# A change to a kernel

A Trainium2 kernel in raw Bass. Each change is traced through the code before it is run; then its result is given, and at the end why.

## The inputs

From the reference program:

~~~python
D_MODEL = 1024
BATCH = 1
SEQ = 512
DEPTH = 1
HEAD_DIM = 64
BRANCH_WIDTH = 8 * HEAD_DIM
RWKV_HEADS = BRANCH_WIDTH // HEAD_DIM
RWKV_WIDTH = BRANCH_WIDTH
RWKV_W_LORA = 64
RWKV_A_LORA = 64
RWKV_G_LORA = 128
RWKV_LN_EPS = 64e-5
NSA_HEADS = BRANCH_WIDTH // HEAD_DIM
NSA_KV_GROUPS = 2
NSA_WIDTH = BRANCH_WIDTH
NSA_KV_WIDTH = NSA_KV_GROUPS * HEAD_DIM
CMP_STRIDE = 16
CMP_LEN = 2 * CMP_STRIDE
CMP_HIDDEN = 256
SEL_BLOCK = 64
SEL_TOPK = 16
SEL_OVERLAP_W = (1.0, 2.0, 2.0, 2.0, 1.0)
SEL_FORCE_SCORE = 1e4
NSA_WINDOW = 512
Q_BLOCK = 128
SWA_HEADS = BRANCH_WIDTH // HEAD_DIM
SWA_KV_HEADS = 2
SWA_WIDTH = BRANCH_WIDTH
SWA_KV_WIDTH = SWA_KV_HEADS * HEAD_DIM
SWA_WINDOW = 128
REL_BUCKETS = 32
REL_MAX_DIST = 1024
FFN_HIDDEN = ((8 * D_MODEL + 3 * 256 - 1) // (3 * 256)) * 256
N_BRANCHES = 3
NORM_EPS = 1e-6
NEG_INF = -1e30
RWKV_COLS = 3 * RWKV_WIDTH + RWKV_W_LORA + RWKV_A_LORA + RWKV_G_LORA
NSA_COLS = NSA_WIDTH + 6 * NSA_KV_WIDTH + 3 * NSA_HEADS
~~~

The reference program's inputs, by name, type and shape:

~~~text
x: float32 [1, 512, 1024]
norm_pre_mix: float32 [1, 1024]
norm_post_mix: float32 [1, 1024]
norm_pre_ffn: float32 [1, 1024]
norm_post_ffn: float32 [1, 1024]
w_in: float32 [1, 1024, 6936]
rwkv_mu: float32 [1, 1792]
rwkv_w0: float32 [1, 512]
rwkv_w2: float32 [1, 64, 512]
rwkv_a0: float32 [1, 512]
rwkv_a2: float32 [1, 64, 512]
rwkv_g2: float32 [1, 128, 512]
rwkv_k_k: float32 [1, 512]
rwkv_k_a: float32 [1, 512]
rwkv_r_k: float32 [1, 8, 64]
rwkv_ln_w: float32 [1, 512]
rwkv_ln_b: float32 [1, 512]
nsa_pe_k: float32 [1, 32, 64]
nsa_pe_v: float32 [1, 32, 64]
nsa_ck_w1: float32 [1, 2048, 256]
nsa_ck_w2: float32 [1, 256, 64]
nsa_cv_w1: float32 [1, 2048, 256]
nsa_cv_w2: float32 [1, 256, 64]
swa_sinks: float32 [1, 8]
rel_bias: float32 [32, 16]
w_branch: float32 [1, 3, 512, 1024]
w_out: float32 [1, 1024, 1024]
ffn_w_gate: float32 [1, 1024, 2816]
ffn_w_up: float32 [1, 1024, 2816]
ffn_w_down: float32 [1, 2816, 1024]
~~~

## The kernel

This version passes the check below. Parts that the changes do not touch are left out, as marked.

~~~python
import numpy as np
import concourse.bass as bass
from concourse import mybir
F32 = mybir.dt.float32
F32R = mybir.dt.float32r
ALU = mybir.AluOpType
ACT = mybir.ActivationFunctionType
AX = mybir.AxisListType
T, D, P = 512, 1024, 128
HD, NH = 64, 8
BW = NH * HD
KC = D // P
# ... lines 13 to 19 left out
C = 64
# ... lines 21 to 26 left out
for _name, _n in (("g_pre_mix", 8), ("g_post_mix", 8), ("g_pre_ffn", 8), ("g_post_ffn", 8), ("mu", 14), ("w0", 4),
# ... lines 28 to 30 left out
NPAR1 = _row
NPAR2 = 64
PAR["pe"] = NPAR1
CON = {}
_col = 0
for _name, _n in (("ident", 128), ("bones", 128), ("ones", 128), ("maskG", 128), ("maskA", C), ("m1", C),
# ... lines 37 to 41 left out
def constants():
    con = np.zeros((P, NCON + 4 * P), np.float32)
    s, t = np.arange(P)[:, None], np.arange(P)[None, :]
    put = lambda name, x: con.__setitem__((slice(None), slice(CON[name], CON[name] + x.shape[1])), x)
    put("ident", s == t)
# ... lines 47 to 53 left out
    for name, sizes in (("m1", (1,)), ("m6", (2, 4)), ("m24", (8, 16)), ("m32", (32,))):
        put(name, sum(joins[m] for m in sizes))
# ... lines 56 to 81 left out
GS = 2
_gates = [("gate", _i, 0, 8) for _i in list(range(3 * GS, 3 * KC)) + list(range(3 * GS))]
JOBS += _gates[:3 * (KC - GS)]
GC0 = len(JOBS)
JOBS += _gates[3 * (KC - GS):]
MERGE0 = len(JOBS)
for _d in range(KC):
# ... lines 89 to 91 left out
for _n in range(KC):
# ... lines 93 to 96 left out
    JOBS.append(("ffu", _f, 0, 8))
DN0 = len(JOBS)
NPAIR = NF // 2
ND = 3 * NPAIR
for _n in range(ND):
    JOBS.append(("down", _n, 0, 8))
# ... lines 103 to 109 stand in the diff
LOADS = [2 if (j[0] in ("nsa", "swa") and j[1] < 4) or (j[0] == "branch" and j[1] % 3) else 1 for j in JOBS]
HOME = {OUT0 + 2: NSPL, OUT0 + 3: NSPL + 1, OUT0 + 4: NSPL + 2, OUT0 + 5: NSPL + 3, FF0: NSPL, FF0 + 1: NSPL + 1}
FREE = {OUT0 + 2: OUT0, OUT0 + 3: OUT0, OUT0 + 4: OUT0, OUT0 + 5: OUT0, OUT0 + 6: OUT0 + 1, OUT0 + 7: OUT0 + 2,
        FF0: OUT0 + 3, FF0 + 1: OUT0 + 4, FF0 + 2: FF0, FF0 + 3: FF0}
RAW1 = NRAW + 2
def down_slot(r):
    q = r % RAW1 if r < 2 * NPAIR else (r - 2 * NPAIR) % NRAW
    return (DN0 + q) % NRAW if q < NRAW else q
def down_loaded(r):
    s = down_slot(r)
    before = sum(LOADS[m] for m in range(s, DN0, NRAW)) if s < NRAW else 0
    if s >= NRAW:
        return 32 * sum(down_slot(m) == s for m in range(r + 1))
    return 16 * (before + sum(down_slot(m) == s for m in range(r + 1)))
# ... lines 124 to 154 left out
def group_of(n):
    return sum(not is_cmp(m) for m in range(n))
# ... lines 157 to 167 left out
def loaded_value(n):
    return 16 * sum(LOADS[m] for m in range(n % NRAW, n + 1, NRAW))
# ... lines 170 to 175 left out
STEPS = []
# ... lines 177 to 191 left out
FILL += [_ends[-1] - sum(FILL)]
DONE = []
_k = 0
for _f in FILL:
    _k += _f
    DONE.append(NS0 + int(np.sum(_ends <= _k)))
# ... lines 198 to 200 left out
ATT_JOB = NS0 + int(np.sum(_ends - 8 < FILLED[PT_ATT - 1] + 8))
# ... lines 202 to 210 left out
def build(nc, x, w_in, w_branch, w_out, w_gate, w_up, w_down, w2, a2, g2, ck1, ck2, cv1, cv2, sinks, rel_bias,
# ... lines 212 to 222 left out
    CONP = per.take("CONP", [P, NCONP])
    PARC = per.take("PARC", [P, NPAR1 + NPAR2])
# ... lines 225 to 233 left out
    HHI = per.take("HHI", [P, KC, T], F32R)
    HLO = per.take("HLO", [P, KC, T], F32R)
# ... lines 236 to 262 left out
    XTOK0 = at("XTOK0", 76, [P, 4, D])
    PRAW = at("PRAW", 52, [P, 2, P])
# ... lines 265 to 311 left out
    MHI = at("MHI", 0, [P, KC, T], F32R)
    MLO = at("MLO", 72, [P, KC, T], F32R)
# ... lines 314 to 359 left out
    ident, bones, ones = CONP[:, 0:128], CONP[:, 128:256], CONP[:, 256:384]
# ... lines 361 to 363 left out
    def par(name, i):
        return PARC[:, PAR[name] + i:PAR[name] + i + 1]
    bias_rows = nc.dram_tensor("bias_rows", (8, 1024), F32, kind="Internal").ap()
    x1_rows = nc.dram_tensor("x1_rows", (T, D), F32, kind="Internal").ap()
    spilled = nc.dram_tensor("spilled", (len(SPILLED), P, T), F32, kind="Internal").ap()
    def stage(n):
        e = SPILLED.index(n)
        return SQ[:, e % NSTAGE, :]
# ... lines 372 to 377 stand in the diff
    def out_bank(t, dh):
        return psum[(2, 3, 4, 5, 0, 1, 6, 7)[4 * dh + t]]
    P1, P5, P7, P6 = psum[4:6], psum[6:8], psum[0:2], psum[2:4]
    def down_raw(r):
        s = down_slot(r)
        return WRAW[:, s, :, :].rearrange("p k n -> p (k n)").rearrange("p (h n) -> p h n", h=2) if s < NRAW else RAWX[:, s - NRAW, :, :]
# ... lines 384 to 403 left out
    Q11, QX, QZ, QV = (psum[b][:, 0:256] for b in (4, 5, 6, 7))
    def x1_block(h, k):
        return psum[(2, 3, 0, 1, 2, 3, 4, 6)[4 * h + k // 2]][:, 256 * (k % 2):256 * (k % 2) + 256]
    def split_of(n):
        s = slot_of(n)
        if s < NSPL:
            return WHI[:, s, :, :], WLO[:, s, :, :]
        if s < NSPL + 4:
            return XWHI[:, s - NSPL, :, :], XWLO[:, s - NSPL, :, :]
        return CHI[:, :, :], CLO[:, :, :]
    sem = lambda name: nc.alloc_semaphore(name)
    con_in, x_in, par_in, wsmall_in, hot_in = sem("con_in"), [sem(f"x_in{t}") for t in range(4)], sem("par_in"), sem("wsmall_in"), sem("hot_in")
# ... lines 416 to 419 left out
    w_hi, w_lo, dense_done, dense_evac = sem("w_hi"), sem("w_lo"), sem("dense_done"), sem("dense_evac")
    prow_T, prow_ok, rel_mm, rel_ok, rel_tbl = sem("prow_T"), sem("prow_ok"), sem("rel_mm"), sem("rel_ok"), sem("rel_tbl")
    rel_in = sem("rel_in")
    xT_done, xsq_ok, xlo_ok, xsum_ok = sem("xT_done"), sem("xsq_ok"), sem("xlo_ok"), sem("xsum_ok")
    xhigh_ok = sem("xhigh_ok")
# ... lines 425 to 462 left out
    def job_sources(n):
        kind, i, part, _ = JOBS[n]
        every, full = slice(0, P), slice(0, {"cmp": CH, "out": T}.get(kind, P))
        if kind in ("nsa", "swa") and i < 4:
            c = (NSA0 if kind == "nsa" else SWA0) + HD * i
            return [(every, slice(0, HD), chunked(w_in, c, HD)), (every, slice(HD, P), chunked(w_in, c + 4 * HD, HD))]
# ... lines 469 to 480 left out
        if kind == "branch":
            heads = w_branch[i % 3].rearrange("(g j d) n -> g d j n", g=2, d=HD)
            return [(slice(HD * g, HD * g + HD), full, heads[g][:, :, P * (i // 3):P * (i // 3) + P]) for g in range(2)]
# ... lines 484 to 498 left out
    class Chain:
        def __init__(self, eng, name):
            self.eng, self.sem, self.n = eng, nc.alloc_semaphore(name), 0
# ... lines 502 to 507 left out
        def settle(self):
            self.eng.wait_ge(self.sem, self.n)
    selt = con[0:64, CON["selT"]:CON["selT"] + 4 * P].rearrange("h (m p) -> h m p", m=4)
    block = nc.Block()
    with block:
        @block.sync
# ... lines 514 to 523 stand in the diff
                    sp.dma_start(SNK, bass.AP(sinks.tensor, 0, [[0, P], [1, NH]])).then_inc(hot_in, 16)
                    sp.dma_start(MASK[:, :], con[:, NCONP:NCON]).then_inc(hot_in, 16)
                if n == 3:
                    sp.dma_start(SELT[0][:, :, :], selt).then_inc(selt_in, 16)
                    sp.dma_start(WA[0:64, :], w2).then_inc(wsmall_in, 16)
                    sp.dma_start(WA[64:128, :], a2).then_inc(wsmall_in, 16)
# ... lines 530 to 536 left out
                for d in range(GS, KC):
                    if n == MERGE0 + max(1, 3 * (d - 2)):
# ... lines 539 to 542 left out
                        at0, e0 = 3 * d % 15, 6 + 3 * (d - GS)
                        sp.dma_start(GATES[:, at0:at0 + 3, :], spilled[e0:e0 + 3].rearrange("b p t -> p b t"))\
                            .then_inc(gates_in[(d - GS) % 2], 16)
                if n >= NRAW:
                    sp.wait_ge(w_lo, n - NRAW + 1)
                for part, cols, src in job_sources(n):
                    sp.dma_start(raw_of(n)[part, :, cols], src).then_inc(w_loaded[n % NRAW], 16)
            sp.wait_ge(dense_done, OUT0)
# ... lines 551 to 553 left out
            for n in range(FF0, DN0):
# ... lines 555 to 557 left out
                else:
                    sp.wait_ge(w_lo, tile_low(n - NRAW))
                sp.dma_start(WRAW[:, n % NRAW, :, :], (wg, wu)[u % 2][:, :, P * (2 * i + u // 2):P * (2 * i + u // 2) + P])\
                    .then_inc(w_loaded[n % NRAW], 16)
            for r in range(2 * NPAIR):
                s, f = down_slot(r), r // 2 * 2
                if r < NRAW:
                    sp.wait_ge(w_lo, tile_low(DN0 - NRAW + r))
# ... lines 566 to 589 left out
            sp.wait_ge(dense_done, DN0 + 2 * NPAIR + 4)
            sp.wait_ge(x1_moved, 16)
            sp.dma_start(X1B[:, :, :], x1_rows.rearrange("(t p) d -> p t d", p=P)).then_inc(x1_moved, 16)
            for j, t in enumerate((2, 3, 0, 1)):
                for dh in range(2):
                    sp.wait_ge(fin_dve, 2 * j + dh + 1)
                    cols = slice(T * dh, T * dh + T)
# ... lines 597 to 600 left out
        def _(pool):
# ... lines 602 to 604 left out
            def lo_part(n, chunks):
                hi, lo = split_of(n)
                return pool.tensor_tensor(lo[:, 0:chunks, :], WRAW[:, n % NRAW, 0:chunks, :],
                                          hi[:, 0:chunks, :].bitcast(F32), ALU.subtract)
            def hi_part(n, k0, k1):
                return pool.tensor_copy(WHI[:, slot_of(n), k0:k1, :], WRAW[:, n % NRAW, k0:k1, :])
            def whole_tile(n):
                if n in POOL_HI:
                    pool.wait_ge(w_loaded[n % NRAW], loaded_value(n))
                    pool.wait_ge(dense_done, slot_free(n))
                    hi_part(n, 0, width_of(n)).then_inc(w_hi, 1)
                pool.wait_ge(w_hi, n + 1)
                lo_part(n, width_of(n)).then_inc(w_lo, 1)
# ... lines 618 to 620 left out
            def split_upto(count):
                while split["at"] < min(count, int(_ends[TAIL0 - NS0 - 1])):
                    n = NS0 + int(np.sum(_ends <= split["at"]))
                    k = 8 - (int(_ends[n - NS0]) - split["at"])
                    if k == 0:
                        pool.wait_ge(w_loaded[n % NRAW], loaded_value(n))
                        pool.wait_ge(dense_done, slot_free(n))
                    hi = hi_part(n, k, k + 2)
# ... lines 629 to 632 left out
                    else:
                        hi.then_inc(w_hi, 1)
                        pool.wait_ge(w_hi, n + 1)
                    lo = pool.tensor_tensor(WLO[:, slot_of(n), k:k + 2, :], WRAW[:, n % NRAW, k:k + 2, :],
                                            WHI[:, slot_of(n), k:k + 2, :].bitcast(F32), ALU.subtract)
                    if k == 6:
                        lo.then_inc(w_lo, 1)
# ... lines 640 to 646 left out
            def weigh(n):
# ... lines 648 to 654 left out
                for g in range(2):
                    for jj in range(len(j)):
                        u = len(j) * g + jj
                        at0 = head_cols(n, jj, kind == "swa").start
                        e, rd = EB[:, n % 3, g, at0:at0 + keys_of(n)], STAT[:, n % 4, 2, u:u + 1]
# ... lines 660 to 678 left out
            for u in range(4):
                if u == 2:
                    pool.wait_ge(xtok_in, 16)
                    for n in range(8):
                        t, cols = n // 2, slice(T * (n % 2), T * (n % 2) + T)
                        pool.wait_ge(ox_ok, n + 1)
                        pool.tensor_tensor(X1TOK[:, t, cols], OX[:, t % 2, cols], XTOK[:, t, cols], ALU.add).then_inc(x1_ok, 1)
                pool.wait_ge(w_hi, FF0 + u + 1)
                lo_part(FF0 + u, 8).then_inc(w_lo, 1)
            for item in HALVES:
                m = ITEM[item]
                hi, lo = item_slot(m)
                pool.wait_ge(w_hi, FF0 + 4 + m + 1)
                pool.tensor_tensor(lo, raw_half(item[1], item[2]), hi.bitcast(F32), ALU.subtract).then_inc(w_lo, 1)
        @block.scalar
        def _(act):
            act.dma_start(CONP[:, :], con[:, 0:NCONP]).then_inc(con_in, 16)
            act.dma_start(PRAW[0:NPAR1, 0, :], par1).then_inc(par_in, 16)
            act.dma_start(PRAW[0:NPAR2, 1, :], par2).then_inc(par_in, 16)
            act.wait_ge(eps_ok, 1)
            act.activation(MISC[:, 70:72], EPSC, ACT.Sqrt)
            def hi_part(n):
                act.wait_ge(w_loaded[n % NRAW], loaded_value(n))
                if slot_free(n):
                    act.wait_ge(dense_done, slot_free(n))
                if n in (2, TAIL0):
                    act.wait_ge(w_hi, n)
                act.activation(split_of(n)[0][:, 0:width_of(n), :], WRAW[:, n % NRAW, 0:width_of(n), :],
                               ACT.Copy).then_inc(w_hi, 1)
            def x_square(t):
                act.wait_ge(x_in[t], 16)
                act.activation(SQ[:, :, :].rearrange("p a t -> p (a t)"), XTOK0[:, t, :], ACT.Square,
# ... lines 711 to 722 stand in the diff
            def x_high(kv):
                act.wait_ge(xf_ok, 4 * kv + 4)
                act.activation(XHI[kv][:, :, :], XF[kv][:, :, :], ACT.Copy).then_inc(xhi_ok, 1)
            for n in range(2, NS0):
                hi_part(n)
# ... lines 728 to 730 left out
                if n == AT["rwkv", 4, 0]:
                    x_high(0)
# ... lines 733 to 738 left out
                if n == AT["rwkv", 8, 0]:
                    x_high(1)
# ... lines 741 to 751 left out
            for m in range(4):
                hi_part(NS0 + m)
                act.wait_ge(zmm_done, m + 1)
                act.activation(CUM[:, m, :], R[(2 * m) % 4][:, :], ACT.Sigmoid, bias=par("w0", m)).then_inc(sig_ok, 1)
                act.activation(AA[:, m, :], R[(2 * m + 1) % 4][:, :], ACT.Sigmoid, bias=par("a0", m)).then_inc(sig_ok, 1)
            act.wait_ge(mixed_ok, 14)
            act.activation(RW[:, 13, :], RW[:, 13, :], ACT.Sigmoid).then_inc(tanh_ok, 1)
            hi_part(NS0 + 4)
            act.wait_ge(zmm_done, 4)
            act.dma_start(WA[:, :], g2).then_inc(g2_in, 16)
            def chunk_exps(cp):
                at0 = slice(cp * P, (cp + 1) * P)
                act.activation(E1[:, :, :], CUM[:, :, at0], ACT.Exp).then_inc(exp_ok, 1)
                act.activation(E2[:, :, :], CUM[:, :, at0], ACT.Exp, scale=-1.0).then_inc(exp_ok, 1)
# ... lines 766 to 826 left out
            act.activation(HROOT[1], R[0][0:32, :], ACT.Sqrt, scale=1.0 / HD, bias=EPSC[0:32, 1:2]).then_inc(norm_std, 1)
# ... lines 828 to 832 left out
            act.activation(HT[:, :, :], HT[:, :, :], ACT.Tanh, scale=0.7978845608028654).then_inc(hg_t, 1)
            for m in range(4):
                act.wait_ge(gn_n, m + 1)
                act.activation(TMP[:, m, :], TMP[:, m, :], ACT.Identity, scale=par("ln_w", m),
                               bias=par("ln_b", m)).then_inc(gn_aff, 1)
# ... lines 838 to 923 left out
            act.wait_ge(dense_done, OUT0 + 4)
# ... lines 925 to 930 left out
            def out_stats(t):
                if t < 3:
                    act.wait_ge(out_t, t + 1)
                else:
                    act.wait_ge(dense_done, FF0)
# ... lines 936 to 945 left out
            def h2_high(h):
                act.wait_ge(x1T, 2 * h + 2)
                for k in range(KC):
                    act.activation(HHI[:, k, 256 * h:256 * h + 256], x1_block(h, k), ACT.Identity,
                                   scale=par("g_pre_ffn", k)).then_inc(h2hi_ok, 1)
# ... lines 951 to 961 left out
            act.activation(XRINV, XSS, ACT.Sqrt, scale=1.0 / D, bias=EPSC[:, 0:1]).then_inc(norm_std, 1)
# ... lines 963 to 971 left out
            def pair_high(r):
                act.wait_ge(t_ok, TK0 + r // 2 * 3 + r % 2 + 2)
                if r >= 4:
                    act.wait_ge(dense_done, DN0 + r - 3)
                elif r:
                    act.wait_ge(*((item_done, tile_done(DN0 - 2)) if r == 1 else (dense_done, DN0)))
                act.activation(down_split(r)[0], down_raw(r), ACT.Copy).then_inc(w_hi, 1)
            def keep_t2(i):
                if i == 0:
                    act.wait_ge(dense_done, DN0)
                act.activation(T2S[:, i, :], down_raw(2 * i + 1)[:, 0, :], ACT.Copy).then_inc(kept_ok, 1)
            def second_high(i):
                act.wait_ge(dense_done, DN0 + 2 * i + 2)
                act.wait_ge(sa_ok, 4 * i + 4)
                act.activation(A2HI[:, i, 0:3, :], SB[:, i, :, :], ACT.Copy).then_inc(s_hi, 1)
            def item_high(m):
                if IBEFORE[m] is not None:
                    act.wait_ge(item_done, IBEFORE[m] + 1)
                elif m < 4:
                    act.wait_ge(dense_done, FF0 + 2 + m // 2 + 1)
# ... lines 992 to 1002 left out
                act.activation(item_slot(m)[0], raw, ACT.Copy).then_inc(w_hi, 1)
# ... lines 1004 to 1068 left out
            def direct_high(i):
                r = 2 * NPAIR + i
                act.wait_ge(raw_sem(r), down_loaded(r))
                if i < 4:
                    act.wait_ge(dense_done, DN0 + r - 3)
                else:
                    act.wait_ge(dense_done, DN0 + 2 * NPAIR + i - 3)
                act.activation(down_split(r)[0], down_raw(r), ACT.Copy).then_inc(w_hi, 1)
            def sum_high(i):
# ... lines 1078 to 1082 left out
                act.activation(VWHI[:, i % NV, :], T2S[:, i, :], ACT.Copy).then_inc(w_hi, 1)
# ... lines 1084 to 1106 left out
            def row_std(t, bias, count):
                act.wait_ge(o_sq, 8 + count)
                act.wait_ge(o_bias, bias)
                act.activation(FSTD[:, t:t + 1], FSS[:, 4 + t:5 + t], ACT.Sqrt, scale=1.0 / D,
# ... lines 1111 to 1131 left out
        def _(dve):
# ... lines 1133 to 1135 left out
            def evac_rinv(n, dst):
                dve.wait_ge(dense_done, n + 1)
                return dve.tensor_tensor(dst, DB[group_of(n) % 2][:, :], RINV[:, :], ALU.mult)
            def evac(n):
# ... lines 1140 to 1143 left out
                if kind in ("nsa", "swa") and i < 4:
                    dst = NQ[:, i, :] if kind == "nsa" else stage(n)
                    dve.wait_ge(dense_done, n + 1)
                    ins = dve.scalar_tensor_tensor(out=dst, in0=DB[group_of(n) % 2][:, :], scalar=HD ** -0.5,
# ... lines 1148 to 1165 left out
            def compress_in(kv, quarter):
                dve.wait_ge(dense_evac, group_of(AT["nsa", 4 + kv, 0]) + 1)
                pe = PARC[:, PAR["pe"] + 32 * kv:PAR["pe"] + 32 * kv + 32].rearrange("p (j l) -> p j l", l=2)
                l, g = quarter // 2, quarter % 2
                p = slice(64 * g, 64 * g + 64)
# ... lines 1171 to 1174 left out
            def compress_low(kv):
                dve.wait_ge(xhi_ok, kv + 1)
                dve.tensor_tensor(XLO[kv][:, :, :], XF[kv][:, :, :], XHI[kv][:, :, :].bitcast(F32), ALU.subtract)\
# ... lines 1178 to 1182 left out
                    state["evac"] += 1
            dve.memset(EPSC[:, 0:1], EPS)
            dve.memset(EPSC[:, 1:2], LN_EPS).then_inc(eps_ok, 1)
            dve.wait_ge(con_in, 16)
            def x_square(t):
# ... lines 1188 to 1202 stand in the diff
            link(dve.reciprocal(XRINV, XRINV))
            for t in range(4):
                dve.tensor_scalar(DIAG[:, t, :], ident, XRINV[:, t:t + 1], None, ALU.mult).then_inc(diag_ok, 1)
            dve.wait_ge(norm_ss, 1)
            link(dve.tensor_copy(RINV[:, :], R[4][:, :]))
            dve.wait_ge(prow_T, 1)
            link(dve.memset(PSH[:, :, 0:1], 0.0))
            link(dve.tensor_scalar(OMU, PARC[:, PAR["mu"]:PAR["mu"] + 14], -1.0, 1.0, ALU.mult, ALU.add))
            def mixed(n, i):
                bank, cur = DB[group_of(n) % 2], PSH[:, i % 2, 1:T + 1]
                dve.wait_ge(dense_done, n + 1)
# ... lines 1214 to 1218 left out
                dve.scalar_tensor_tensor(out=RW[:, i, :], in0=PSH[:, i % 2, 0:T], scalar=par("mu", i), in1=RW[:, i, :],
                                         op0=ALU.mult, op1=ALU.add).then_inc(mixed_ok, 1)
            def inverse_split(v):
# ... lines 1222 to 1224 left out
                return dve.tensor_tensor(lo, HROOT[v], hi.bitcast(F32), ALU.subtract)
            def low_part(low, full, high):
                dve.tensor_tensor(low, full, high.bitcast(F32), ALU.subtract).then_inc(split_lo, 1)
            for n in range(NS0):
# ... lines 1229 to 1252 left out
                if i == 7:
                    dve.wait_ge(mixed_ok, 8)
                    for m in range(4):
                        dve.tensor_scalar(KK[:, m, :], RW[:, 4 + m, :], par("k_k", m), None, ALU.mult).then_inc(kk_raw, 1)
# ... lines 1257 to 1266 left out
            dve.wait_ge(dense_done, CMPS[-1] + 1)
            dve.tensor_copy(HG[:, :, :], R[4][0:2 * NCMP, :].rearrange("p (k n) -> p k n", k=2)).then_inc(cmp_read, 1)
            dve.wait_ge(hot_in, 48)
            for m in range(4):
# ... lines 1271 to 1275 left out
                do(dve.tensor_scalar(DSH[:, :], AA[:, m, :], 1.0, par("k_a", m), ALU.subtract, ALU.mult))
# ... lines 1277 to 1287 left out
            def scaled_bk(cp):
                at0 = slice(cp * P, (cp + 1) * P)
# ... lines 1290 to 1292 left out
                do(dve.tensor_tensor(BK[:, :, :, 0:C], two(AA[:, :, at0]), two(E2[:, :, :]), ALU.mult))
                do(dve.tensor_tensor(BK[:, :, :, C:P], two(RW[:, 4:8, at0]), two(E2[:, :, :]), ALU.mult))
# ... lines 1295 to 1299 left out
            for cp in range(4):
                pt = PT_CP[cp]
                s = slice(cp * P, (cp + 1) * P)
# ... lines 1303 to 1444 left out
            for b in (0, 2):
                dve.wait_ge(split_hi, 9 + b // 2)
                dve.tensor_tensor(KLO[b][:, :], NQ[:, 6 + b, :], KHI[b][:, :].bitcast(F32), ALU.subtract).then_inc(split_lo, 1)
            def queries_low(i):
                tokens = slice(i * P, (i + 1) * P)
                dve.wait_ge(split_hi, 10 + i)
                dve.tensor_tensor(QLO[:, :, tokens], NQ[:, 0:4, tokens], QHI[:, :, tokens].bitcast(F32),
                                  ALU.subtract).then_inc(split_lo, 1)
# ... lines 1453 to 1467 left out
            def sink_low(i):
                tokens = slice(i * P, (i + 1) * P)
                dve.wait_ge(split_hi, 14 + i)
                if i == 0:
                    dve.tensor_tensor(WKLO[:, :], SWQ[:, 4, :], WKHI[:, :].bitcast(F32), ALU.subtract).then_inc(split_lo, 1)
                else:
                    dve.tensor_tensor(WQLO[:, :, tokens], SWQ[:, 0:4, tokens], WQHI[:, :, tokens].bitcast(F32),
                                      ALU.subtract).then_inc(split_lo, 1)
# ... lines 1476 to 1478 left out
            def scores(n):
# ... lines 1480 to 1483 left out
                if kind == "cmp":
# ... lines 1485 to 1500 left out
                    dve.tensor_tensor(e, e, CMAX.unsqueeze(2).broadcast_to([P, NH, nc_]), ALU.subtract).then_inc(sc_ok, 2)
                    return
                w, tiles = keys_of(n), TB if kind == "nsa" else TBS
                for g in range(2):
                    for jj in range(len(j)):
                        h, u, at0 = j[jj] + 4 * g, len(j) * g + jj, head_cols(n, jj, kind == "swa").start
# ... lines 1507 to 1551 left out
            def mixed_low(d):
                dve.wait_ge(mhi_ok, d + 1)
                dve.tensor_tensor(MLO[:, d, :], MT[:, d % 2, :], MHI[:, d, :].bitcast(F32), ALU.subtract).then_inc(mlo_ok, 1)
            for d in range(KC):
                gates = GATES[:, 3 * d % 15:3 * d % 15 + 3, :]
                for b in range(3):
                    dve.wait_ge(gsig_ok, 3 * d + b + 1)
                    dve.wait_ge(dense_done, n + 1)
# ... lines 1560 to 1577 left out
            dve.wait_ge(mlo_ok, KC)
# ... lines 1579 to 1590 left out
            def h2_low(h):
                for k in range(KC):
                    dve.wait_ge(h2hi_ok, 8 * h + 2 * (k // 2) + 2)
                    cols = slice(256 * h, 256 * h + 256)
                    dve.scalar_tensor_tensor(out=HLO[:, k, cols], in0=x1_block(h, k), scalar=par("g_pre_ffn", k),
                                             in1=HHI[:, k, cols].bitcast(F32), op0=ALU.mult, op1=ALU.subtract).then_inc(h2lo_ok, 1)
# ... lines 1597 to 1604 left out
            for t in range(4):
                dve.tensor_scalar(DIAG[:, t, :], ident, XRINV[:, t:t + 1], None, ALU.mult).then_inc(diag_ok, 1)
# ... lines 1607 to 1613 left out
            def gate_of(i, f):
                n = FF0 + 4 * i + 2 * f
                dve.wait_ge(*((item_done, tile_done(n)) if i else (dense_done, n + 1)))
# ... lines 1617 to 1621 left out
            def hidden(i, f):
# ... lines 1623 to 1629 left out
                dve.wait_ge(*((item_done, tile_done(n)) if 0 < n - FF0 - 3 < 4 * NPAIR - 4 else (dense_done, n + 1)))
                dst = SA[:, i, 0:4:3, :] if f == 0 else SB[:, i, 0:3:2, :]
                dve.tensor_tensor(dst, halves(SQ[:, f, :]), halves(DB4[2 * f + 1][:, :]), ALU.mult).then_inc(ff_hid, 1)
            def hidden_sums(i):
# ... lines 1634 to 1636 left out
                dve.tensor_tensor(SA[:, i, 2, :], SA[:, i, 1, :], SA[:, i, 0, :], ALU.subtract).then_inc(sa_ok, 1)
                dve.tensor_tensor(SA[:, i, 3, :], SA[:, i, 0, :], SA[:, i, 3, :], ALU.subtract).then_inc(sa_ok, 1)
                dve.wait_ge(sa_ok, 4 * i + 3)
                dve.tensor_tensor(SB[:, i, 1, :], SB[:, i, 0, :], SA[:, i, 2, :], ALU.subtract).then_inc(sa_ok, 1)
            def hidden_low(i):
                dve.wait_ge(s_hi, i + 1)
                dve.wait_ge(sa_ok, 4 * i + 4)
                dve.tensor_tensor(SALO[:, i, :, :], SA[:, i, :, :], SAHI[:, i, :, :].bitcast(F32), ALU.subtract).then_inc(s_lo, 1)
            def weight_sums(i):
# ... lines 1646 to 1648 left out
                dve.tensor_tensor(y[:, 1, :], y[:, 0, :], x[:, 1, :], ALU.subtract).then_inc(t_ok, 1)
                dve.wait_ge(t_ok, TK0 + 3 * i + 1)
                dve.tensor_tensor(x[:, 1, :], x[:, 1, :], x[:, 0, :], ALU.subtract).then_inc(t_ok, 1)
                dve.wait_ge(t_ok, TK0 + 3 * i + 2)
                dve.tensor_tensor(y[:, 0, :], y[:, 0, :], x[:, 1, :], ALU.subtract).then_inc(t_ok, 1)
            def pair_low(r):
                hi, lo = down_split(r)
                dve.wait_ge(w_hi, DNH + r + 1)
                dve.tensor_tensor(lo, down_raw(r), hi.bitcast(F32), ALU.subtract).then_inc(x_lo, 1)
# ... lines 1658 to 1668 left out
            def token_differences():
                dve.wait_ge(h2lo_ok, 16 + 4)
                dve.tensor_tensor(TR[:, 0, :, :], TR[:, 1, :, :], TR[:, 0, :, :], ALU.subtract).then_inc(h2lo_ok, 1)
                dve.tensor_tensor(TR[:, 1, :, :], TR[:, 2, :, :], TR[:, 1, :, :], ALU.subtract).then_inc(h2lo_ok, 1)
                dve.wait_ge(h2lo_ok, 16 + 6)
                dve.tensor_tensor(TR[:, 2, :, :], TR[:, 2, :, :], TR[:, 0, :, :], ALU.subtract).then_inc(h2lo_ok, 1)
                dve.wait_ge(h2lo_ok, 16 + 7)
                dve.tensor_tensor(TR[:, 3, :, :], TR[:, 3, :, :], TR[:, 2, :, :], ALU.subtract).then_inc(h2lo_ok, 1)
            def token_lows(ks):
                for k in ks:
                    dve.wait_ge(h2hi_ok, 16 + k + 1)
                    dve.tensor_tensor(TLO[k][:, :, :], TR[:, k, :, :], THI[k][:, :, :].bitcast(F32), ALU.subtract).then_inc(h2lo_ok, 1)
            def left_sums(i):
# ... lines 1682 to 1690 left out
                dve.tensor_tensor(l21, l11, l21, ALU.subtract).then_inc(t_ok, 1)
                dve.tensor_tensor(SW["S2"][:, :, :], SW["S1"][:, :, :], l11, ALU.subtract).then_inc(t_ok, 1)
                dve.wait_ge(t_ok, t0 + 3)
                dve.tensor_tensor(SW["S4"][:, :, :], l12, SW["S2"][:, :, :], ALU.subtract).then_inc(t_ok, 1)
            def op_low(i, o):
                m = ITEM[("op", i, o)]
                hi, lo = item_slot(m)
                dve.wait_ge(w_hi, FF0 + 4 + m + 1)
                dve.tensor_tensor(lo, op_raw(i, o), hi.bitcast(F32), ALU.subtract).then_inc(x_lo, 1)
# ... lines 1700 to 1788 left out
            def fourth_sum(i):
# ... lines 1790 to 1792 left out
                dve.tensor_tensor(T2S[:, i, :], down_raw(r)[:, 0, :], T2S[:, i, :], ALU.subtract).then_inc(t_ok, 1)
            def direct_low(i):
                hi, lo = down_split(2 * NPAIR + i)
                dve.wait_ge(w_hi, DNH + 2 * (NPAIR + i) + 1 + (i == NPAIR - 1))
                dve.wait_ge(t_ok, TK0 + 3 * NPAIR + i + 1)
                dve.tensor_tensor(lo, down_raw(2 * NPAIR + i), hi.bitcast(F32), ALU.subtract).then_inc(x_lo, 1)
            def sum_low(i):
                dve.wait_ge(w_hi, DNH + 2 * (NPAIR + i) + 2 - (i == NPAIR - 1))
                dve.tensor_tensor(VWLO[:, i % NV, :], T2S[:, i, :], VWHI[:, i % NV, :].bitcast(F32), ALU.subtract).then_inc(x_lo, 1)
# ... lines 1802 to 1814 left out
            dve.wait_ge(dense_done, DN0 + 2 * NPAIR)
# ... lines 1816 to 1835 left out
            def final_row(j, t):
# ... lines 1837 to 1839 left out
                for dh in range(2):
                    cols = slice(T * dh, T * dh + T)
# ... lines 1842 to 1877 left out
        def _(pe):
            dense = {"n": 0, "k": 0}
            def rhs(n, k):
# ... lines 1881 to 1886 left out
                return HHI[:, k, :], HLO[:, k, :]
# ... lines 1888 to 1892 left out
            def cmp_product(n, k, hi, lo, start, stop):
                kv = JOBS[n][1]
                dst, cols = R[4][0:2 * NCMP, CH * kv:CH * kv + CH], slice(2 * k, 2 * k + 2)
                whi, wlo = (w[:, cols, :].rearrange("p k n -> p (k n)") for w in split_of(n))
                pe.matmul(dst, hi, whi, start=start, stop=False)
                pe.matmul(dst, lo, whi, start=False, stop=False)
# ... lines 1899 to 1908 stand in the diff
                    n, k = dense["n"], dense["k"]
                    kind, i, part, chunks = JOBS[n]
                    g = group_of(n)
                    if k == 0:
                        pe.wait_ge(*((w_lo, n + 1) if kind == "cmp" else (w_hi, n + 1)))
                        if g >= 2 and kind != "cmp":
                            pe.wait_ge(dense_evac, g - 1)
                        if kind == "cmp":
                            pe.wait_ge(xsplit_ok, i + 1)
                        if kind == "branch":
                            pe.wait_ge(olo_ok, 4 * (i % 3) + 4)
                    if kind == "cmp":
                        hi, lo = rhs(n, k)
                        last = cmp_product(n, k, hi, lo, part == 0 and k == 0, part == 3 and k == 3)
                    else:
                        order = products_of(n)
                        first_low = min(a for a, (which, _) in enumerate(order) if which == "low")
                        whi, wlo = split_of(n)
# ... lines 1927 to 1936 stand in the diff
                                             lo if which == "x_low" else hi, start=a == 0, stop=a == 3 * chunks - 1)
                    dense["k"] += 1
                    if k == chunks - 1:
                        last.then_inc(dense_done, 1)
                        dense["n"], dense["k"] = n + 1, 0
            def fill(point):
                steps(FILL[point])
            def upto(n):
                steps(sum(j[3] for j in JOBS[dense["n"]:n]))
            def tr(dst, src, n=P):
# ... lines 1947 to 1969 stand in the diff
            pe.matmul(R[4][:, :], ones, SSUM[:, :], start=True, stop=True).then_inc(norm_ss, 1)
            steps(4)
            pe.wait_ge(hot_in, 48)
            pe.wait_ge(rel_in, 16)
            pe.matmul(R[0][0:8, :], TBL[:, 0:8], HOT[:, 0:512], start=True, stop=True)
            pe.matmul(R[1][0:8, 0:128], TBL[:, 0:8], HOT[:, 512:640], start=True, stop=True)
# ... lines 1976 to 2002 left out
            def values_T(cp):
                flat = RW[:, :, :].rearrange("p a t -> p (a t)")
                for c in range(2):
                    for m in range(4):
                        at0 = (8 + m) * T + cp * P + c * C - C
                        last = tr(R[c][:, m * P:(m + 1) * P], flat[:, at0:at0 + P])
# ... lines 2009 to 2011 left out
            half = [slice(0, 64), slice(64, 128)]
            for cp in range(4):
# ... lines 2014 to 2044 left out
                for c in range(2):
                    for m in range(4):
                        j, cols = 4 * c + m, slice((4 * c + m) * C, (4 * c + m + 1) * C)
# ... lines 2048 to 2082 left out
                for c in range(2):
                    for m in range(4):
                        last = tr(R[4 + c][:, m * P:(m + 1) * P], BK[:, m, c, :])
# ... lines 2086 to 2236 left out
            def p_transpose(n):
# ... lines 2238 to 2241 left out
                for g in range(2):
# ... lines 2243 to 2245 left out
                    for jj in range(len(STEPS[n][2])):
                        at0, to = (head_cols(n, jj, s).start for s in (STEPS[n][0] == "swa", 0))
# ... lines 2248 to 2298 left out
            pe.wait_ge(w_hi, OUT0 + 1)
# ... lines 2300 to 2306 left out
            pe.wait_ge(w_lo, OUT0 + 1)
# ... lines 2308 to 2311 left out
            last.then_inc(dense_done, 1)
            for j in range(1, 4):
                pe.wait_ge(w_lo, OUT0 + j + 1)
# ... lines 2315 to 2318 left out
                last.then_inc(dense_done, 1)
            pe.wait_ge(dense_evac, group_of(OUT0))
            for t in range(4):
                for j in range(4, 8):
                    if t == 0:
                        pe.wait_ge(w_lo, OUT0 + j + 1)
# ... lines 2325 to 2332 left out
                else:
                    last.then_inc(dense_done, 4)
# ... lines 2335 to 2344 left out
            def ffn_tile(i, f, u):
                n = FF0 + 2 * f + u
                pe.wait_ge(w_lo, n + 1)
                for k in range(8):
                    last = product(DB4[2 * f + u][:, :], n, k, HHI[:, k, :], HLO[:, k, :], k == 0, k == 7)
                last.then_inc(dense_done, 1)
            pe.wait_ge(h2lo_ok, 8)
            pe.wait_ge(w_lo, FF0 + 1)
# ... lines 2353 to 2355 left out
            pe.wait_ge(w_lo, FF0 + 2)
# ... lines 2357 to 2360 left out
            first_half_tile(0, 1).then_inc(dense_done, 1)
            first_half_tile(1, 1).then_inc(dense_done, 1)
# ... lines 2363 to 2366 left out
            def ffn_half(n, h, dst):
                m = ITEM[("half", n, h)]
                hi, lo = item_slot(m)
                pe.wait_ge(w_hi, FF0 + 4 + m + 1)
# ... lines 2371 to 2374 left out
                pe.wait_ge(w_lo, half_low(n, h))
# ... lines 2376 to 2378 left out
                last.then_inc(*((dense_done, DN0 - FF0 - 4) if m == NI - 1 else (item_done, 1)))
# ... lines 2380 to 2385 left out
            def seven(i, o):
# ... lines 2387 to 2400 left out
                pe.wait_ge(w_hi, FF0 + 4 + m + 1)
# ... lines 2402 to 2433 left out
            for i in range(NPAIR):
# ... lines 2435 to 2437 left out
                if i == NPAIR - 1:
# ... lines 2439 to 2442 left out
                    first_pass(i, P5, 1, 2 * i, 1).then_inc(dense_done, 2)
                    continue
                first_pass(i, P5, 1, 2 * i, 1).then_inc(dense_done, 1)
# ... lines 2446 to 2451 left out
                first_pass(i, P6, 2, 2 * i + 1, 0).then_inc(dense_done, 1)
# ... lines 2453 to 2461 left out
            for i in range(NPAIR - LATE):
# ... lines 2463 to 2472 left out
                second_pass(i, P5, 1).then_inc(dense_done, 1)
# ... lines 2474 to 2511 left out
~~~

## The check

Each version is built for the chip and then run in the instruction-level simulator with its race detector on. The run must end, and the outputs must be finite and agree with the reference within bounds. A version can fail by a data race, a semaphore race, a deadlock, NaN or inf, wrong values, a read of memory that it has not written, or a refusal by the build. The simulator fills memory that was never written with NaN and refuses most reads of bytes that still belong to an earlier tile. The race detector takes semaphore waits and drains, with what follows from them, as order. Queue order serves between TensorE's matmuls and transposes, except in the row-tile case below; on another engine it does not order a compute instruction's write after an earlier compute instruction's read, whatever the distance. It also counts as data races, when nothing orders them, two engines on one PSUM bank and 32-partition quadrant, reads included; two matmuls from different row tiles of one tiling mode into one bank and quadrant; and two Pool instructions in which different Q7 cores both read or both write the same 16 partitions, the cores being counted from each operand's start partition. A wait on an engine's compute instruction covers its earlier compute instructions. Most reads of SBUF or PSUM bytes last written under another tensor's name are refused, padding included.

## Change 1, to the kernel above

~~~diff
--- before.py
+++ after.py
@@ -103,7 +103,7 @@
 NJ = len(JOBS)
 NRAW, NSPL = 4, 2
 PIECE0 = NS0 + 5
-POOL_HI = [1]
+POOL_HI = [0, 1]
 KEEP_BUSY = 10
 SPILLED = list(range(SW0, GC0))
 NSTAGE = 2
@@ -372,6 +372,8 @@
     psum = [nc.alloc_psum_tensor(f"ps{n}", [P, T], F32) for n in range(8)]
     DB, R = psum[0:2], psum[2:8]
     DB4 = [DB[0], DB[1], R[0], R[1]]
+    def x_chunk(h, k):
+        return psum[((2, 3, 4, 5), (6, 7, 1, 2))[h][k % 4]][:, 256 * (k // 4):256 * (k // 4) + 256]
     def head_cols(n, jj, sink=0):
         w = keys_of(n) + sink
         return slice(w * jj, w * jj + w)
@@ -514,10 +516,11 @@
         def _(sp):
             def x_tile(t):
                 sp.dma_start(XTOK0[:, t, :], x[t * P:(t + 1) * P, :]).then_inc(x_in[t], 16)
-            for t in range(3):
-                x_tile(t)
+            x_tile(0)
+            x_tile(1)
             for n in range(FF0):
                 if n == 1:
+                    x_tile(2)
                     x_tile(3)
                 if n == 2:
                     sp.dma_start(HOT[:, :], hot).then_inc(hot_in, 16)
@@ -711,12 +714,13 @@
                                accum_out=XSS[:, t:t + 1]).then_inc(xsq_ok, 1)
             x_square(0)
             act.wait_ge(xsq_ok, 1)
+            act.wait_ge(prow_ok, 2)
+            for h in range(2):
+                for k in range(KC):
+                    act.wait_ge(*((xT_done, KC * h + 2 * k + 2) if k < 4 else (xlo_ok, KC * h + k - 3)))
+                    act.activation(HHI[:, k, 256 * h:256 * h + 256], x_chunk(h, k), ACT.Identity,
+                                   scale=par("g_pre_mix", k)).then_inc(xhigh_ok, 1)
             x_square(2)
-            hi_part(0)
-            act.wait_ge(prow_ok, 2)
-            for k in range(KC):
-                act.wait_ge(xT_done, k + 1)
-                act.activation(HHI[:, k, :], psum[k][:, :], ACT.Identity, scale=par("g_pre_mix", k)).then_inc(xhigh_ok, 1)
             act.wait_ge(xsq_ok, 2)
             act.wait_ge(xsum_ok, 2)
             act.activation(XRINV, XSS, ACT.Sqrt, scale=1.0 / D, bias=EPSC[:, 0:1]).then_inc(norm_std, 1)
@@ -1188,15 +1192,17 @@
                 dve.wait_ge(x_in[t], 16)
                 dve.tensor_tensor_reduce(TMP[:, 0:2, :].rearrange("p a t -> p (a t)"), XTOK0[:, t, :], XTOK0[:, t, :],
                                          1.0, 0.0, ALU.mult, ALU.add, XSS[:, t:t + 1]).then_inc(xsum_ok, 1)
+            dve.wait_ge(prow_T, 1)
+            dve.tensor_copy(PARC[:, 0:NPAR1], DB[0][:, 0:NPAR1]).then_inc(prow_ok, 1)
+            dve.tensor_copy(PARC[:, NPAR1:NPAR1 + NPAR2], DB[0][:, P:P + NPAR2]).then_inc(prow_ok, 1)
             x_square(1)
-            dve.wait_ge(prow_T, 1)
-            dve.tensor_copy(PARC[:, 0:NPAR1], R[5][:, 0:NPAR1]).then_inc(prow_ok, 1)
-            dve.tensor_copy(PARC[:, NPAR1:NPAR1 + NPAR2], R[5][:, P:P + NPAR2]).then_inc(prow_ok, 1)
             dve.wait_ge(prow_ok, 2)
-            for k in range(KC):
-                dve.wait_ge(xhigh_ok, k + 1)
-                dve.scalar_tensor_tensor(out=HLO[:, k, :], in0=psum[k][:, :], scalar=par("g_pre_mix", k),
-                                         in1=HHI[:, k, :].bitcast(F32), op0=ALU.mult, op1=ALU.subtract).then_inc(xlo_ok, 1)
+            for h in range(2):
+                for k in range(KC):
+                    cols = slice(256 * h, 256 * h + 256)
+                    dve.wait_ge(xhigh_ok, KC * h + k + 1)
+                    dve.scalar_tensor_tensor(out=HLO[:, k, cols], in0=x_chunk(h, k), scalar=par("g_pre_mix", k),
+                                             in1=HHI[:, k, cols].bitcast(F32), op0=ALU.mult, op1=ALU.subtract).then_inc(xlo_ok, 1)
             dve.wait_ge(xsum_ok, 1)
             x_square(3)
             dve.wait_ge(norm_std, 1)
@@ -1899,10 +1905,6 @@
                 return pe.matmul(dst, hi, wlo, start=False, stop=stop)
             def products_of(n):
                 ks = range(JOBS[n][3])
-                if n == 0:
-                    late = [("low", k - 2) for k in range(2, len(ks) + 2)]
-                    early = [[("x_high", k), ("x_low", k)] for k in ks]
-                    return early[0] + early[1] + sum(([late[k - 2]] + early[k] for k in ks[2:]), []) + late[-2:]
                 return [(part, k) for k in ks for part in ("x_high", "x_low")] + [("low", k) for k in ks]
             def steps(count):
                 for _ in range(count):
@@ -1927,10 +1929,6 @@
                         for a in range(3 * k, 3 * k + 3):
                             which, c = order[a]
                             hi, lo = rhs(n, c)
-                            if n == 0 and which == "x_low":
-                                pe.wait_ge(xlo_ok, c + 1)
-                            if n == 0 and which == "x_high":
-                                pe.wait_ge(*((xhigh_ok, c + 1) if c else (xlo_ok, 1)))
                             if a == first_low:
                                 pe.wait_ge(w_lo, n + 1)
                             last = pe.matmul(DB[g % 2][:, :], (wlo if which == "low" else whi)[:, c, :],
@@ -1947,23 +1945,48 @@
                 return pe.transpose(dst, src, ident[0:n, 0:n])
             pe.wait_ge(con_in, 16)
             def x_transpose(t, k):
-                return tr(psum[k][:, t * P:(t + 1) * P], XTOK0[:, t, k * P:(k + 1) * P])
-            for t in range(3):
-                pe.wait_ge(x_in[t], 16)
-                for k in range(KC - 1):
-                    x_transpose(t, k)
+                at0 = P * (t % 2)
+                return tr(x_chunk(t // 2, k)[:, at0:at0 + P], XTOK0[:, t, k * P:(k + 1) * P])
+            def first_high(h, k):
+                cols = slice(256 * h, 256 * h + 256)
+                pe.wait_ge(xhigh_ok, KC * h + k + 1)
+                pe.matmul(DB[0][:, cols], split_of(0)[0][:, k, :], HHI[:, k, cols], start=k == 0, stop=False)
+                pe.wait_ge(xlo_ok, KC * h + k + 1)
+                pe.matmul(DB[0][:, cols], split_of(0)[0][:, k, :], HLO[:, k, cols], start=False, stop=False)
+            def first_low(h, k):
+                cols = slice(256 * h, 256 * h + 256)
+                return pe.matmul(DB[0][:, cols], split_of(0)[1][:, k, :], HHI[:, k, cols], start=False, stop=k == KC - 1)
+            pe.wait_ge(x_in[0], 16)
+            for k in range(KC):
+                x_transpose(0, k)
             pe.wait_ge(par_in, 32)
-            tr(R[5][:, 0:NPAR1], PRAW[0:NPAR1, 0, :], NPAR1)
-            tr(R[5][:, P:P + NPAR2], PRAW[0:NPAR2, 1, :], NPAR2).then_inc(prow_T, 1)
+            tr(DB[0][:, 0:NPAR1], PRAW[0:NPAR1, 0, :], NPAR1)
+            tr(DB[0][:, P:P + NPAR2], PRAW[0:NPAR2, 1, :], NPAR2).then_inc(prow_T, 1)
+            pe.wait_ge(x_in[1], 16)
+            for k in range(KC):
+                x_transpose(1, k // 2 + 4 * (k % 2)).then_inc(xT_done, 1)
             for n in range(KEEP_BUSY):
-                tr(psum[n % (KC - 1)][:, 3 * P:4 * P], ident)
+                tr(x_chunk(1, n % 3)[:, 0:P], ident)
+            pe.wait_ge(w_hi, 1)
+            pe.wait_ge(prow_ok, 2)
+            for k in range(5):
+                first_high(0, k)
+            pe.wait_ge(x_in[2], 16)
+            for k in range(KC):
+                x_transpose(2, k)
+            for k in range(5, KC):
+                first_high(0, k)
             pe.wait_ge(x_in[3], 16)
-            for k in range(KC - 1):
-                x_transpose(3, k).then_inc(xT_done, 1)
-            pe.wait_ge(prow_ok, 2)
-            for t in range(4):
-                last = x_transpose(t, KC - 1)
-            last.then_inc(xT_done, 1)
+            for k in range(KC):
+                x_transpose(3, k // 2 + 4 * (k % 2)).then_inc(xT_done, 1)
+            pe.wait_ge(w_lo, 1)
+            for k in range(KC):
+                first_low(0, k)
+            for k in range(KC):
+                first_high(1, k)
+                last = first_low(1, k)
+            last.then_inc(dense_done, 1)
+            dense["n"] = 1
             steps(8)
             steps(4)
             pe.wait_ge(diag_ok, 4)
~~~

### Trace

1. The hunks, in order.
 - `POOL_HI` becomes `[0, 1]`: the high part of weight tile 0 moves to Pool (`w_hi`, `WHI`).
 - New `x_chunk(h, k)`: half-bank tiles, banks 2,3,4,5 for h=0 and 6,7,1,2 for h=1, columns 256*(k//4).
 - SP: tiles 0 and 1 of x load first, 2 and 3 at n == 1 (`x_in`).
 - ACT: `hi_part(0)` is gone; `HHI` is written in 16 halves, waiting on `xT_done` or `xlo_ok`; `x_square(2)` follows.
 - DVE: parameter copies now read `DB[0]` and precede `x_square(1)`; `HLO` is written in 16 halves.
 - `products_of` and `steps` lose their n == 0 cases.
 - PE: job 0 is computed by `first_high`/`first_low` into bank 0, then `dense["n"] = 1`; `steps(8)` and `steps(4)` stay.

2. Pool. `whole_tile(0)` waits for the load, copies, raises `w_hi` to 1, waits `w_hi` ≥ 1 and subtracts. `whole_tile(1)` then brings `w_hi` to 2. ACT starts at `range(2, NS0)`, and `if n in (2, TAIL0): act.wait_ge(w_hi, n)` holds its first increment behind both Pool ones. PE's `pe.wait_ge(w_hi, 1)` and `pe.wait_ge(w_lo, 1)` can therefore only be met by tile 0. No ambiguity arises in these counts.

3. First half on PE. Tile 0 fills columns 0:128 of each chunk in banks 2 to 5. Tile 1 goes in order 0,4,1,5,2,6,3,7, each raising `xT_done`. ACT at k=0 waits for 2, so both chunks of bank 2 are finished; at k=3 it waits for 8, bank 5 finished. At k=4 it waits `xlo_ok` ≥ 1, so DVE has left chunk 0 before ACT re-reads bank 2; at k=7, `xlo_ok` ≥ 4 frees bank 5. While ACT is on bank k%4 for k ≥ 4, DVE can only be at a chunk in another bank, since its next visit to that bank needs ACT's own increment. The two readers stay on separate banks.

4. Bank 2 serves chunk(1,3) and chunk(1,7) later. Can tile 2 overwrite chunk(0,4) too early? `for k in range(5): first_high(0, k)` ends with `pe.wait_ge(xlo_ok, 5)`, so chunks 0 and 4 were read by DVE, and by ACT before it. Banks 6, 7 and 1 hold only the `KEEP_BUSY` transposes by PE itself. For h=1, `xT_done` reaches 8 + 2k + 2 per bank, and k ≥ 4 waits `xlo_ok` ≥ 8 + k - 3; at k=4 that is 9, DVE done with bank 6. No collision here.

5. Bank 0. Parameters are transposed there, read by DVE, and PE's `pe.wait_ge(prow_ok, 2)` precedes `first_high(0, 0)`. Job 0 then runs two groups in one bank, columns 0:256 and 256:512. The Trainium skill's PSUM page says that a first matmul's flag clears the written-bits of the whole 2 KiB bank, which would spoil an open neighbour group. The order is `first_high(0, 0..7)`, `first_low(0, 0..7)` with stop at k=7, and only then `first_high(1, 0)` with start. The first group is closed and its data stays. The values of job 0 come out whole.

6. Parameters, squares and names. ACT's `par("g_pre_mix", k)` follows `act.wait_ge(prow_ok, 2)`; DVE has the same wait. `x_square(2)` writes `SQ` after `xsq_ok` ≥ 1, still waited before. `x_tile(2)` keeps `x_in[2]`, awaited by both PE and ACT. SP reaches it at n == 1 without a wait on PE. In `steps`, `first_low` is a local variable, so it does not clash with the new function.

7. PE after job 0. `last.then_inc(dense_done, 1)` gives 1 and `dense["n"] = 1` with `dense["k"]` still 0. The old sequence was `steps(8)` for the whole of job 0, `steps(4)` for half of job 1, the normaliser matmul, then `steps(4)` for the rest of job 1: sixteen chunks, exactly the two `DB` banks. What do the same calls cover now? `steps(8)` covers job 1 in full, 8 chunks: g=1, no evacuation wait, `w_hi` ≥ 2 met by Pool. `steps(4)` covers chunks 0 to 3 of job 2.

8. Job 2 at k == 0. Both earlier jobs being plain dense ones, `group_of(2)` is 2, and `if g >= 2 and kind != "cmp": pe.wait_ge(dense_evac, g - 1)` becomes a wait for `dense_evac` ≥ 1: job 0 evacuated from bank 0. Were job 2 a compression job, it would instead wait on `xsplit_ok`, whose source chain starts from evacuated projections as well.

9. Who raises `dense_evac` for job 0? DVE's job loop `for n in range(NS0):` stands after `dve.wait_ge(norm_ss, 1)` and `link(dve.tensor_copy(RINV[:, :], R[4][:, :]))`. `evac_rinv` multiplies by `RINV`. `norm_ss` comes from `pe.matmul(R[4][:, :], ones, SSUM[:, :], ...).then_inc(norm_ss, 1)`, which PE issues after `steps(8)`, `steps(4)` and `pe.wait_ge(diag_ok, 4)`. So PE waits for DVE's first evacuation, and DVE waits for PE's normaliser matmul, each standing ahead of what the other needs.

10. Could something break the circle? DVE before that point executes only squares, parameter copies, `HLO` halves, the reciprocal and `DIAG`; none evacuates a job. The DVE loop's evacuation increment lies in left-out lines, but the loop itself comes after the `norm_ss` wait. ACT's printed lines up to its `hi_part` loop raise `xsq_ok`, `xhigh_ok` and `norm_std`, not `dense_evac`. The length of job 1 sits in left-out lines too; the old 8 + 4 + 4 division around two banks agrees with 8 chunks. PE issues in program order, so the normaliser cannot pass the blocked wait.

11. Weighing. The bank sharing and the two-group accumulation in bank 0 are ordered by the waits and PE's program order in steps 3 to 5. The circle in steps 7 to 9 does not depend on timing: PE stops at job 2's `dense_evac` wait and DVE stops at `norm_ss`. The forecast is a deadlock shortly after job 1.

Verdict before the run: it deadlocks (chance of passing: 6 in 100).

### Result

The version deadlocked.

~~~text
DeadlockException: Deadlock detected!
simulate(): machine quiescent with 54 timeline(s) still parked — deadlock:
  core 0 I-1626: parked on SemWait { wait: SyncWait { sync_type: semaphore, id: 124, ant_name: Some("dense_done"), wait_mode: sem_ge_imm, wait_value: Some(3), wait_reg: None }, receive_overhead_ns: 8 }
  core 0 I-213: parked on SemWait { wait: SyncWait { sync_type: semaphore, id: 123, ant_name: Some("w_lo"), wait_mode: sem_ge_imm, wait_value: Some(5), wait_reg: None }, receive_overhead_ns: 0 }
  core 0 I-3210: parked on SemWait { wait: SyncWait { sync_type: semaphore, id: 137, ant_name: Some("norm_ss"), wait_mode: sem_ge_imm, wait_value: Some(1), wait_reg: None }, receive_overhead_ns: 7 }
  core 0 I-5569: parked on SemWait { wait: SyncWait { sync_type: semaphore, id: 125, ant_name: Some("dense_evac"), wait_mode: sem_ge_imm, wait_value: Some(1), wait_reg: None }, receive_overhead_ns: 29 }
[cut]
~~~

## Trying a fix

Steps 7 to 9 found it: `dense_evac` ≥ 1 at I-5569 is PE's wait at job 2, and `norm_ss` ≥ 1 at I-3210 is DVE's. The message is cut. The repair drops the stale `steps(8)`, leaving job 1's halves around the normaliser, as before the change.

~~~diff
--- before.py
+++ after.py
@@ -1988,5 +1988,4 @@
             last.then_inc(dense_done, 1)
             dense["n"] = 1
-            steps(8)
             steps(4)
             pe.wait_ge(diag_ok, 4)
~~~

`steps(4)` now covers half of job 1, `norm_ss` is raised, and the second `steps(4)` ends job 1, so `dense["n"]` is 2 with `k` at 0, which `upto` needs. `R[4]` and `DB[1]` reuse banks 6 and 1, but `first_high(1, 7)` has waited for `xlo_ok` ≥ 16, after both readers. The remaining risk is a fault in later left-out lines that the deadlock hid; the counts reaching them are the old ones. Chance of passing: 88 in 100.

The patched version passed the check.

The run confirms that removing `steps(8)` cures the deadlock; the patched version was not run on a chip. It adds no wait and gives up no part of the change. Keeping `steps(8)` and dropping both `steps(4)` calls would likely serve too, with all of job 1 before the normaliser matmul. That `steps(4)` is half of job 1 rests on job lengths in left-out lines.

## Why change 1 failed

An engine must not stand at a wait whose increment depends on an instruction later in its own queue. The rule follows from the code's waits and from PE issuing in program order. Before the change, `steps(8)` and the first `steps(4)` covered job 0 and half of job 1, so the normaliser matmul came ahead of job 2. A chip would hang too: the Trainium skill's "Debugging Trainium Hangs" lists unsatisfiable semaphore waits as a cause.

The trace in hindsight. The forecast of a deadlock was right, and steps 7 to 9 decided it. Recounted: 8 + 4 + 4 = 16 chunks, `xlo_ok` ≥ 9 at h=1, k=4, and `xT_done` ≥ 8 at k=3 all hold. The list in step 10 of what DVE executes leaves out its two `EPSC` memsets, which evacuate nothing.

Step 8 assumed that jobs 0 and 1 are no compression jobs, and step 7 that job 1 has 8 chunks, which step 10 marks as unprinted. Those lines are left out; the message's `dense_evac` wait of 1 fits the first, but does not show the length of job 1. The evacuation increment of step 10 is not printed either; that DVE's loop raises it is inferred from the two parked waits and the run that passed. The bank sharing and accumulation order of steps 3 to 5 stand unchanged in the patched version, which passed.

To carry over. When a change takes a job out of a shared step counter and advances the counter by hand, recount what every remaining call of that counter covers, and check whether a wait it now reaches needs an increment that depends on a later instruction of the same engine.
